# A change to a kernel

A Trainium2 kernel in Tile for eight cores. Each change is traced through the code before it is run; then its result is given, and at the end why.

## The inputs

From the reference program:

~~~python
D_MODEL = 1024
BATCH = 1
SEQ = 512
DEPTH = 2
CHUNK = 64
Q_BLOCK = 128
EPS = 1e-6
ML_HEADS = 4
ML_HD = 256
ML_W = ML_HEADS * ML_HD
ML_CONV = 4
GLA_HEADS = 4
GLA_DK = 64
GLA_DV = 128
GLA_WK = GLA_HEADS * GLA_DK
GLA_W = GLA_HEADS * GLA_DV
GLA_RANK = 16
GLA_TAU = 16.0
DSA_HEADS = 4
DSA_HD = 128
DSA_W = DSA_HEADS * DSA_HD
IDX_HEADS = 8
IDX_DIM = 64
TOPK_MAX = 256
REL_BUCKETS = 32
REL_MAX_DIST = 128
D_MIX = ML_W + GLA_W + DSA_W
COLUMN_LAYOUT = (
    ('ml_q', ML_W), ('ml_k', ML_W), ('ml_v', ML_W), ('ml_o', ML_W), ('ml_z', ML_W),
    ('ml_i', ML_HEADS), ('ml_f', ML_HEADS),
    ('gla_q', GLA_WK), ('gla_k', GLA_WK), ('gla_v', GLA_W), ('gla_a', GLA_RANK), ('gla_r', GLA_W),
    ('dsa_q', DSA_W), ('dsa_k', DSA_W), ('dsa_v', DSA_W), ('dsa_z', DSA_W),
    ('idx_q', IDX_HEADS * IDX_DIM), ('idx_k', IDX_DIM), ('idx_w', IDX_HEADS),
)
N_IN = sum(width for _, width in COLUMN_LAYOUT)
kernel_name = 'hybrid_mlstm_gla_dsa_block'
def setup_float32(seed: int = 0) -> dict:
    key = jax.random.key(0)
    ks = jax.random.split(key, 16)
    f32 = jnp.float32
    def nrm(k, shape, scale):
        return jax.random.normal(k, shape, f32) * scale
    x = nrm(ks[0], (BATCH, SEQ, D_MODEL), 1.0)
    norm_g = 1.0 + nrm(ks[1], (DEPTH, D_MODEL), 0.02)
    w_in = nrm(ks[2], (DEPTH, D_MODEL, N_IN), D_MODEL ** -0.5)
    ml_conv_w = nrm(ks[3], (DEPTH, ML_CONV, 2 * ML_W), ML_CONV ** -0.5)
    ml_conv_b = nrm(ks[4], (DEPTH, 2 * ML_W), 0.02)
    ml_b_i = nrm(ks[5], (DEPTH, ML_HEADS), 0.1)
    ml_b_f = jnp.linspace(3.0, 6.0, ML_HEADS, dtype=f32)[None, :] + nrm(ks[6], (DEPTH, ML_HEADS), 0.1)
    ml_norm_g = 1.0 + nrm(ks[7], (DEPTH, ML_W), 0.02)
    gla_w_a = nrm(ks[8], (DEPTH, GLA_RANK, GLA_WK), GLA_RANK ** -0.5)
    gla_b_a = nrm(ks[9], (DEPTH, GLA_WK), 0.02)
    gla_norm_g = 1.0 + nrm(ks[10], (DEPTH, GLA_W), 0.02)
    dsa_q_g = 1.0 + nrm(ks[11], (DEPTH, DSA_HD), 0.02)
    dsa_k_g = 1.0 + nrm(ks[12], (DEPTH, DSA_HD), 0.02)
    w_out = nrm(ks[13], (DEPTH, D_MIX, D_MODEL), D_MIX ** -0.5)
    rel_bias = nrm(ks[14], (REL_BUCKETS, DSA_HEADS), 0.2)
    return {'x': x, 'norm_g': norm_g, 'w_in': w_in, 'ml_conv_w': ml_conv_w, 'ml_conv_b': ml_conv_b,
            'ml_b_i': ml_b_i, 'ml_b_f': ml_b_f, 'ml_norm_g': ml_norm_g, 'gla_w_a': gla_w_a,
            'gla_b_a': gla_b_a, 'gla_norm_g': gla_norm_g, 'dsa_q_g': dsa_q_g, 'dsa_k_g': dsa_k_g,
            'w_out': w_out, 'rel_bias': rel_bias}
def setup_float32(seed=0):
    import zlib
    import numpy as np
    out = dict(_drawn_inputs(seed))
    spreads = {}
    factors = {'ml_conv_b': 7.647,
     'ml_b_i': 64.0,
     'ml_norm_g': 4.67,
     'gla_b_a': 8.0,
     'gla_norm_g': 7.009,
     'dsa_q_g': 8.0,
     'dsa_k_g': 8.0,
     'rel_bias': 19.316}
    for name, (base, spread) in spreads.items():
        noise = np.random.default_rng([zlib.crc32(name.encode()), seed]).standard_normal(out[name].shape)
        drawn = base * np.exp(spread * noise) if base else spread * noise
        out[name] = jnp.asarray(drawn.astype(out[name].dtype))
    for name, factor in factors.items():
        out[name] = (out[name] * factor).astype(out[name].dtype)
    return out
def setup_inputs():
    return {k: jnp.asarray(v).astype(jnp.bfloat16) for k, v in setup_float32(0).items()}
~~~

## The kernel

This version passes the check below. Parts that the changes do not touch are left out, as marked.

~~~python
import math
import numpy as np
import ml_dtypes
from concourse import mybir, bass
ACT = mybir.ActivationFunctionType
ALU = mybir.AluOpType
AX = mybir.AxisListType
bf = mybir.dt.bfloat16
f32 = mybir.dt.float32
EPS = 1e-6
G8 = [list(range(8))]
OFF = {}
# ... lines 13 to 18 left out
    OFF[_n] = _o
    _o += _w
ML = dict(q=0, k=256, v=512, o=768, z=1024, i=1280, f=1281, dk=1282, dv=1410)
GD = dict(iq=0, ik=512, iw=576, gq=584, gk=648, gv=712, gr=840, ga=968, dq=984, dz=1496)
# ... lines 23 to 53 left out
def kernel(tc, ins, outs):
    nc = tc.nc
    V, S, P, T, SY = nc.vector, nc.scalar, nc.gpsimd, nc.tensor, nc.sync
    pid = nc.partition_id()
    hd = pid % 4
# ... lines 59 to 61 left out
    c_idf = nc.inline_tensor(np.eye(128, dtype=np.float32), name="c_idf")
# ... lines 63 to 72 left out
    with tc.sbuf_pool(name="sb", bufs=1) as sp, tc.psum_pool(name="ps", bufs=1) as pp, tc.tile_pool(name="dr", bufs=1, space=bass.MemoryType.DRAM) as dp:
        def mm(shape=(128, 512)):
            return pp.tile(list(shape), f32, name="mm", tag="mm", bufs=4)
        def tp(shape=(128, 512)):
            return pp.tile(list(shape), bf, name="tp", tag="tp", bufs=2)
        def ac(shape=(128, 512)):
            return pp.tile(list(shape), f32, name="ac", tag="ac", bufs=2)
        def tpf(shape=(128, 512)):
            return pp.tile(list(shape), f32, name="tpf", tag="tp", bufs=2)
        pools = [sp]
        def st(shape, dt=f32, name=None, **kw):
            return pools[-1].tile(list(shape), dt, name=name, **kw)
        def keep(shape, dt=f32, name=None, **kw):
            return sp.tile(list(shape), dt, name=name, tag=name, **kw)
        def local(fn, nm, *a):
            with tc.sbuf_pool(name=nm, bufs=1, reuse_waits="tile") as q:
                pools.append(q)
                fn(*a)
                pools.pop()
        xs = st([128, 4, 1024], bf, "xs", tag="big")
        xv = ins["x"][0].rearrange("(n p) d -> p n d", p=128)
        idb = st([128, 128], bf, "idb")
# ... lines 95 to 122 stand in the diff
        P.memset(mhalf[:], -0.5)
        W = [st([128, 8, WCOLS], bf, f"W{l}") for l in range(2)]
        wo = [st([128, 16, 128], bf, f"wo{l}") for l in range(2)]
        ysA = st([128, 512], bf, "ysA")
        ysB = st([128, 512], bf, "ysB")
        kvs = st([128, 1024], bf, "kvs")
# ... lines 129 to 136 stand in the diff
            P.tensor_scalar(out, in_, 1.0 / n, EPS, ALU.mult, ALU.add)
            P.tensor_tensor(out=out, in0=out, in1=mhalf[: out.shape[0], : out.shape[1]], op=ALU.pow)
        rs = st([128, 4], f32, "rs")
        hrs = st([128, 4], f32, "hrs")
        rs2 = st([128, 4], f32, "rs2")
        rsh = st([128, 4], f32, "rsh")
# ... lines 143 to 193 stand in the diff
        def load(l, dst, src, n):
            wv = ins["w_in"][l].rearrange("(k p) c -> p k c", p=128)
            return W[l][:, :, dst:dst + n], wv[:, :, src]
        def ml_loads(l):
            def ld(nm):
                o, i = load(l, ML[nm], bass.ds(hd * 256 + OFF["ml_" + nm], 256), 256)
                SY.dma_start(out=o, in_=i)
            c = Ctx()
            for nm, col in (("dk", "dsa_k"), ("dv", "dsa_v")):
                o, i = load(l, ML[nm], bass.ds(hd * 128 + OFF[col], 128), 128)
# ... lines 204 to 222 stand in the diff
            SY.dma_start(out=c.g[:], in_=ins["ml_norm_g"][l][bass.ds(hd * 256, 256)].rearrange("(d p) -> p d", p=128))
            return c
        def gd_loads(l, c, part):
            def small(o, i):
                SY.dma_start(out=o, in_=i)
            def head(nm, col, n):
                o, i = load(l, GD[nm], bass.ds(hd * n + OFF[col], n), n)
# ... lines 230 to 252 left out
            else:
                for nm in ("z", "q"):
                    o, i = load(l, GD["d" + nm], slice(OFF["dsa_" + nm], OFF["dsa_" + nm] + 512), 512)
                    SY.dma_start(out=o, in_=i)
        def wo_loads(l):
            cs = bass.ds(pid * 128, 128)
            w = ins["w_out"][l]
            for a in range(2):
                SY.dma_start(out=wo[l][:, 8 * a:8 * a + 8, :], in_=w[1024 * a:1024 * a + 1024, cs].rearrange("(k p) c -> p k c", p=128))
        def proj(c, w, ct):
# ... lines 263 to 269 stand in the diff
        def ml1(l, c):
# ... lines 271 to 307 stand in the diff
            V.tensor_copy(biff[:], c.bif[:])
            c.gf = gf = st([128, 2], f32, "gf")
            V.tensor_copy(gf[:], c.g[:])
# ... lines 311 to 346 stand in the diff
                V.scalar_tensor_tensor(qk[:], th[:], 1.0, cv[:], ALU.add, ALU.mult)
                c.qk[ct] = qk
            def pa_(n):
                pa = mm()
                for k in range(8):
                    T.matmul(pa[:], lhsT=X[k][:, n * 128:(n + 1) * 128], rhs=w[:, k, 512:1024], start=k == 0, stop=k == 7)
                S.activation(c.vt[:, n, 0:256], pa[:, 0:256], ACT.Copy, scale=rs[:, n:n + 1])
                S.activation(c.to[:, n, :], pa[:, 256:512], ACT.Tanh, scale=hrs[:, n:n + 1])
# ... lines 355 to 361 left out
            def gate0():
                V.tensor_scalar(li[:], ifc[:, 0, :], biff[:, 0:1], None, ALU.add)
                V.tensor_scalar(xf[:], ifc[:, 1, :], biff[:, 1:2], None, ALU.add)
                S.activation(t1[:], xf[:], ACT.Abs)
                S.activation(t1[:], t1[:], ACT.Exp, scale=-1.0)
                S.activation(t1[:], t1[:], ACT.Ln, bias=1.0)
                lf = c.lf
                V.scalar_tensor_tensor(lf[:, 0:4], xf[:], 0.0, t1[:], ALU.min, ALU.subtract)
                V.tensor_copy(lf[:, 5:6], lf[:, 0:1])
                V.tensor_tensor(lf[:, 6:7], lf[:, 0:1], lf[:, 1:2], ALU.add)
                V.tensor_tensor(lf[:, 7:8], lf[:, 6:7], lf[:, 2:3], ALU.add)
            def gate1():
                lf = c.lf
                Fp = tpf((128, 4))
                T.matmul(Fp[:], lhsT=trif, rhs=lf[:, 0:4], start=True, stop=False)
                T.matmul(Fp[:], lhsT=onesf[:], rhs=lf[:, 4:8], start=False, stop=True)
                V.tensor_copy(Fs[:], Fp[:])
                V.tensor_tensor(a[:], li[:], Fs[:], ALU.subtract)
                V.tensor_copy(ab[:], a[:].unsqueeze(2).to_broadcast([128, 4, 128]))
            def gate2():
                Ap = tpf()
                for n in range(4):
                    T.matmul(Ap[:, n * 128:(n + 1) * 128], lhsT=ab[:, n, :], rhs=idf[:], start=True, stop=True)
                Mb = st([128, 4, 128], f32, "Mb")
                c.Mf = Mb[:].rearrange("p a b -> p (a b)")
                V.tensor_tensor_scan(c.Mf, Ap[:], zer[:].to_broadcast([128, 512]), 0.0, ALU.max, ALU.max)
                c.Md = st([128, 4, 128], f32, "Md")
                V.tensor_tensor(c.Md[:], Mb[:], mskf.unsqueeze(1).to_broadcast([128, 4, 128]), ALU.add)
                mx = st([128, 4, 128], f32, "mx")
                V.tensor_tensor(mx[:], Mb[:], idf[:].unsqueeze(1).to_broadcast([128, 4, 128]), ALU.mult)
                Mc = st([128, 4], f32, "Mc")
                V.tensor_reduce(Mc[:], mx[:], AX.X, ALU.add)
# ... lines 394 to 412 stand in the diff
            ml3(c)
        def ml_qk(c):
            c.Wt = []
            for i in range(4):
                n = 512 - 128 * i
                E = st([128, n], f32, f"E{i}", tag=f"E{i}")
                S.activation(E[:, 0:128], c.Md[:, i, :], ACT.Exp, scale=-1.0, bias=c.a[:, i:i + 1])
# ... lines 420 to 427 left out
        def ml3(c):
            Wt = c.Wt
            w4 = st([128, 4, 256], f32, "w4", tag="w4")
# ... lines 431 to 434 left out
            for n in range(4):
                ps = mm()
                for i in range(n + 1):
                    T.matmul(ps[:, 0:257], lhsT=Wt[i][:, 128 * (n - i):128 * (n - i) + 128], rhs=c.vt[:, i, 0:257], start=i == 0, stop=i == n)
# ... lines 439 to 455 stand in the diff
            V.tensor_scalar(ysB[:], pts[1][:], c.gf[:, 1:2], None, ALU.mult)
        def gd1(l, c):
# ... lines 458 to 478 stand in the diff
            S.activation(sgn[:], pw[:], ACT.Sign)
            dsg = st([128, 8, 128], bf, "dsg")
            V.tensor_tensor(dsg[:], idb[:].unsqueeze(1).to_broadcast([128, 8, 128]), sgn[:].unsqueeze(2).to_broadcast([128, 8, 128]), ALU.mult)
            iqT = st([128, 4, 128], bf, "iqT")
            for q2 in range(2):
                ps = mm((128, 256))
                for q in range(2):
                    for k in range(8):
# ... lines 487 to 492 stand in the diff
                pr = slice(64 * (h % 2), 64 * (h % 2) + 64)
                T.matmul(qs[h][:], lhsT=iqT[pr, h // 2, :], rhs=ikT[pr, :], start=True, stop=True)
                rh = st([128, 512], bf, "rh", tag="rh", bufs=4)
                if h % 2 == 0:
                    S.activation(rh[:], qs[h][:], ACT.Relu, scale=aiw[:, h:h + 1])
# ... lines 498 to 506 left out
            def vra(n, k0=0, k1=8):
                if k0 == 0:
                    vp[n] = tpf()
                for k in range(k0, k1):
                    T.matmul(vp[n][:, 0:272], lhsT=X[k][:, n * 128:(n + 1) * 128], rhs=w[:, k, GD["gv"]:GD["gv"] + 272], start=k == 0, stop=k == 7)
            def vra_out(n):
                ps = vp[n]
                S.activation(c.at[:, n, :], ps[:, 256:272], ACT.Copy, scale=rs[:, n:n + 1])
# ... lines 515 to 534 stand in the diff
            sm = st([128, 512], f32, "sm")
            q = st([128, 8], f32, "qst")
            V.scalar_tensor_tensor(sm[:], sc[:], 1.0, radm[:], ALU.mult, ALU.mult, accum_out=q[:, 0:1])
            sn = st([128, 512], f32, "sn")
            P.tensor_tensor(out=sn[:], in0=sm[:], in1=admT[:, 0:512], op=ALU.add)
# ... lines 540 to 546 left out
            V.scalar_tensor_tensor(q[:, 5:6], q[:, 4:5], rowc[:, 2:3], q[:, 1:2], ALU.mult, ALU.add)
            V.reciprocal(q[:, 7:8], q[:, 6:7])
            V.tensor_scalar(c.s[:], sn[:], q[:, 5:6], q[:, 7:8], ALU.add, ALU.mult)
        def bias_stores():
            SY.dma_start(out=scr[:].rearrange("(p f) -> p f", p=128), in_=bsb[:].rearrange("p a b -> p (a b)"))
            skew = scr[127:127 + 128 * 2559].rearrange("(p f) -> p f", f=2559)
            for h in range(4):
# ... lines 554 to 566 stand in the diff
            P.tensor_tensor(out=c.tr[:], in0=c.tr[:], in1=c.rr[:], op=ALU.mult)
            P.tensor_tensor(out=c.rr[:], in0=c.rr[:], in1=c.tr[:], op=ALU.add)
            pat = tp()
            for n in range(4):
                T.transpose(pat[0:16, n * 128:(n + 1) * 128], c.at[:, n, :], idb[:])
            aT = st([16, 512], bf, "aT")
            S.activation(aT[:], pat[0:16, :], ACT.Copy)
# ... lines 574 to 595 left out
            pq = mm()
# ... lines 597 to 646 left out
            V.tensor_tensor(qkI[:], pq[:].rearrange("p (a b) -> p a b", a=4), Ex[:], ALU.mult)
        def gd3(l, c, kvr):
            uu, pe_, gv, rr, smf, cc8, ju, qkI = c.uu, c.pe, c.gv, c.rr, c.smf, c.cc8, c.ju, c.qkI
            L = []
            def logits(h):
                ps = mm()
# ... lines 653 to 670 stand in the diff
            V.tensor_scalar(cc8[:, 2:3], cc8[:, 1:2], 7.0, None, ALU.min)
            j8 = st([128, 8], f32, "j8")
            V.scalar_tensor_tensor(j8[:], io8[:, 0:8], cc8[:, 2:3], m8[:], ALU.is_equal, ALU.mult, accum_out=cc8[:, 3:4])
            mneg = st([128, 512], bf, "mneg")
# ... lines 675 to 680 stand in the diff
            kBt = st([128, 4, 64], bf, "kBt")
            S.activation(kBt[:].rearrange("p a b -> p (a b)"), ptb[:, 0:256], ACT.Copy)
            sps = tpf()
            for n in range(3):
                T.matmul(sps[0:64, n * 128:(n + 1) * 128], lhsT=kBt[:, n, :], rhs=gv[:, n, :], start=True, stop=True)
# ... lines 686 to 692 stand in the diff
            yd = st([128, 4, 128], bf, "yd")
# ... lines 694 to 700 left out
            pts = {}
# ... lines 702 to 705 left out
            def trp(h):
                pts[h] = tp()
                for n in range(4):
                    T.transpose(pts[h][:, n * 128:(n + 1) * 128], Pm[h][:, n * 128:(n + 1) * 128], idb[:])
            def cpt(h):
                V.tensor_copy(PT[h][:], pts[h][:])
            def pv(h):
                for n in range(4):
# ... lines 714 to 728 stand in the diff
            cpt(0)
            for n in range(4):
                on = o[:, n * 128:(n + 1) * 128]
                T.matmul(on, lhsT=AT[:, n, :], rhs=gv[:, n, :], start=True, stop=n == 0)
                if n > 0:
                    T.matmul(on, lhsT=qkB[0:64, n, :], rhs=Sb[:, n - 1, :], start=False, stop=True)
# ... lines 735 to 757 left out
            for n in range(4):
                V.scalar_tensor_tensor(yg[:, n, :], o[:, n * 128:(n + 1) * 128], sso[:, n:n + 1], rr[:, n, :], ALU.mult, ALU.mult)
                T.transpose(pty[:, n * 128:(n + 1) * 128], yg[:, n, :], idb[:])
            S.activation(ysB[:], pty[:], ACT.Copy, scale=smf[:, 1:2])
        admT = st([128, 1024], bf, "admT")
        rowc = st([128, 4], f32, "rowc")
        io8 = st([128, 10], f32, "io8")
        gown = st([128, 1], bf, "gown")
# ... lines 766 to 772 stand in the diff
                if body is not None:
                    body()
                cc.wait_inc(cc.sems[0], inc, acquire=[dst[:]])
        def const_loads():
            SY.dma_start(out=trm[:], in_=c_tri[:, :])
            SY.dma_start(out=admT[:], in_=c_adm[bass.ds(hd * 128, 128), :])
            SY.dma_start(out=rowc[:], in_=c_row[bass.ds(hd * 128, 128), :])
            SY.dma_start(out=io8[:], in_=c_io[:, :])
# ... lines 781 to 788 left out
        for l in range(2):
            c = ctx[l][1]
            with tc.If(pid < 4) as cond:
                if l == 0:
                    ctx[0][0] = ml_loads(0)
                    const_loads()
                local(ml1, f"ml1_{l}", l, ctx[l][0])
# ... lines 796 to 806 stand in the diff
                    gd_loads(1, c, 3)
                with tc.manual_schedule(engines=GE):
                    local(gd1, f"gd1_{l}", l, c)
            kvr = st([128, 8, 1024], bf, "kvr", tag="big")
            def second():
                with tc.If(pid < 4) as cond:
                    if l == 0:
                        ctx[1][0] = ml_loads(1)
                    local(ml2, f"ml2_{l}", l, ctx[l][0])
                with cond.Else():
                    with tc.manual_schedule(engines=GE):
# ... lines 818 to 828 left out
            yA = st([128, 8, 512], bf, "yA", tag="yA")
            yB = st([128, 8, 512], bf, "yB", tag="yB")
            with tc.collective(replica_groups=G8, shared_outs=[yA[:], yB[:]], sems=2) as cc:
                pat_ = "R p f -> S p R f"
                ia = cc.remote_dma_broadcast_einops(yA[:], ysA[:], remote_sem=cc.sems[0], repeat=pat_)
                ib = cc.remote_dma_broadcast_einops(yB[:], ysB[:], remote_sem=cc.sems[1], repeat=pat_)
                cc.wait_inc(cc.sems[0], ia, acquire=[yA[:]])
# ... lines 836 to 841 stand in the diff
                    gd_loads(1, ctx[1][1], 1)
                wo_loads(1)
                ps = mm()
                for h in range(4):
                    T.matmul(ps[:], lhsT=wo[0][:, 2 * h, :], rhs=yA[:, h, :], start=h == 0, stop=False)
                    T.matmul(ps[:], lhsT=wo[0][:, 12 + h, :], rhs=yA[:, 4:8, h * 128:(h + 1) * 128], start=False, stop=False)
# ... lines 848 to 854 left out
                sq = st([128, 512], bf, "sq")
# ... lines 856 to 867 left out
                X = [rxx[:, k, 0:512] for k in range(8)]
                Xall = rxx[:, :, 0:512]
            else:
                pq = [mm((128, 256)) for _ in range(2)]
                for n in range(4):
                    o = pq[n // 2][:, (n % 2) * 128:(n % 2) * 128 + 128]
                    sl = slice(n * 128, (n + 1) * 128)
                    if n % 2 == 0:
                        T.matmul(pq[n // 2][:], lhsT=zerb[:, 0:128], rhs=onesb[:, 0:256], start=True, stop=False)
                    for h in range(4):
                        T.matmul(o, lhsT=yA[:, h, sl], rhs=wo[1][:, 2 * h, :], start=False, stop=False)
                        T.matmul(o, lhsT=yA[:, 4 + n, h * 128:(h + 1) * 128], rhs=wo[1][:, 12 + h, :], start=False, stop=False)
                    T.matmul(o, lhsT=x1[:, sl], rhs=idf[:], start=False, stop=False)
# ... lines 881 to 898 stand in the diff
                        )
        region.__exit__(None, None, None)
~~~

## The check

Each version is built for the chip and then run in the instruction-level simulator with its race detector on. The run must end, and the outputs must be finite and agree with the reference within bounds. A version can fail by a data race, a semaphore race, a deadlock, NaN or inf, wrong values, a read of memory that it has not written, or a refusal by the build. The simulator fills memory that was never written with NaN and refuses most reads of bytes that still belong to an earlier tile. Tile gives a tile its slot at its first write; tiles of one tag take their slots in the order in which the code first writes them, while other ready work may be reordered; a deadlock over slots is found when the kernel is built. The race detector takes semaphore waits and drains, with what follows from them, as order. Queue order serves between TensorE's matmuls and transposes, except in the row-tile case below; on another engine it does not order a compute instruction's write after an earlier compute instruction's read, whatever the distance. It also counts as data races, when nothing orders them, two engines on one PSUM bank and 32-partition quadrant, reads included; two matmuls from different row tiles of one tiling mode into one bank and quadrant; and two Pool instructions in which different Q7 cores both read or both write the same 16 partitions, the cores being counted from each operand's start partition. A wait on an engine's compute instruction covers its earlier compute instructions. Most reads of SBUF or PSUM bytes last written under another tensor's name are refused, padding included.

## Change 1, to the kernel above

~~~diff
--- before.py
+++ after.py
@@ -95,28 +95,27 @@
         S.dma_start(out=idb[:], in_=c_idb[:, :])
         for n in range(4):
             SY.dma_start(out=xs[:, n, :], in_=xv[:, n, :])
+        zer = st([128, 1], f32, "zer")
+        V.memset(zer[:], 0.0)
+        biasT = st([128, 4, 512], bf, "biasT")
+        V.memset(biasT[:, 0, :], 0.0)
+        scra = st([128, 1], f32, "scra")
+        S.activation(scra[:], zer[:], ACT.Tanh)
         ohs = st([32, 640], bf, "ohs")
         rbs = st([32, 4], bf, "rbs")
+        g0 = st([128, 8], bf, "g0")
+        idf = st([128, 128], f32, "idf")
+        S.dma_start(out=g0[:], in_=ins["norm_g"][0].rearrange("(k p) -> p k", p=128))
         S.dma_start(out=ohs[:], in_=c_oh[:, bass.ds(384 - hd * 128, 640)])
         S.dma_start(out=rbs[:], in_=ins["rel_bias"][:, :])
-        g0 = st([128, 8], bf, "g0")
-        S.dma_start(out=g0[:], in_=ins["norm_g"][0].rearrange("(k p) -> p k", p=128))
-        idf = st([128, 128], f32, "idf")
-        S.dma_start(out=idf[:], in_=c_idf[:, :])
         trm = st([128, 256], f32, "trm")
         trif, mskf = trm[:, 0:128], trm[:, 128:256]
-        biasT = st([128, 4, 512], bf, "biasT")
-        V.memset(biasT[:, 0, :], 0.0)
-        zer = st([128, 1], f32, "zer")
-        V.memset(zer[:], 0.0)
-        scra = st([128, 1], f32, "scra")
-        S.activation(scra[:], zer[:], ACT.Tanh)
         onesf = st([128, 128], f32, "onesf")
         V.memset(onesf[:], 1.0)
         onesb = st([1, 512], bf, "onesb")
-        V.memset(onesb[:], 1.0)
+        P.memset(onesb[:], 1.0)
         zerb = st([1, 128], bf, "zerb")
-        V.memset(zerb[:], 0.0)
+        P.memset(zerb[:], 0.0)
         onecol = st([128, 1], bf, "onecol")
         V.memset(onecol[:], 1.0)
         mhalf = st([128, 4], f32, "mhalf")
@@ -129,8 +128,9 @@
         P.memset(kvs[:], 0.0)
         scr = dp.tile([128 * 2560], bf, name="scr")
         g0f = st([128, 8], f32, "g0f")
-        def warm_pe(k):
-            ps = mm()
+        def warm_pe(k, ps=None):
+            if ps is None:
+                ps = mm()
             for _ in range(k):
                 T.matmul(ps[:], lhsT=biasT[:, 0, 0:128], rhs=biasT[:, 0, :], start=True, stop=True)
         def rsq(out, in_, n):
@@ -143,51 +143,51 @@
         rbc = st([128, 512], f32, "rbc")
         PE = mybir.EngineType.PE
         POOL = mybir.EngineType.Pool
+        def rs_vec():
+            V.tensor_scalar(hrs[:], rs[:], 0.5, None, ALU.mult)
+            V.tensor_tensor(rs2[:], rs[:], rs[:], ALU.mult)
+            V.tensor_scalar(rsh[:], rs2[:], 0.5, None, ALU.mult)
         def rs_small(l):
             if l == 1:
                 V.tensor_reduce(ss[:], rxx_[0][:, :, 512:520].rearrange("p r (a t) -> p t r a", a=2), AX.XY, ALU.add)
-            rsq(rs[:], ss[:], 1024.0)
-            V.tensor_scalar(hrs[:], rs[:], 0.5, None, ALU.mult)
-            V.tensor_tensor(rs2[:], rs[:], rs[:], ALU.mult)
-            V.tensor_scalar(rsh[:], rs2[:], 0.5, None, ALU.mult)
+                rsq(rs[:], ss[:], 1024.0)
+                rs_vec()
         def rs_spread(ps):
             rb4 = st([128, 4, 128], f32, "rb4")
             V.tensor_copy(rb4[:], rs[:].unsqueeze(2).to_broadcast([128, 4, 128]))
             for n in range(4):
                 T.matmul(ps[:, n * 128:(n + 1) * 128], lhsT=rb4[:, n, :], rhs=idf[:], start=True, stop=True)
-        PRE = tc.manual_schedule(engines={PE, mybir.EngineType.DVE, mybir.EngineType.Activation})
-        PRE.__enter__()
-        warm_pe(6)
         rb128 = st([32, 4, 128], bf, "rb128")
-        V.tensor_copy(rb128[:], rbs[:].unsqueeze(2).to_broadcast([32, 4, 128]))
         bsb = st([128, 4, 640], bf, "bsb", tag="yB")
         ss = st([128, 4], f32, "ss")
         sqj = st([128, 1024], bf, "sqj", tag="yA")
+        sqd = st([128, 1024], bf, "sqd", tag="tr")
+        xg0 = st([128, 8, 512], bf, "xg0", tag="X")
+        PRE = tc.manual_schedule(engines={PE, mybir.EngineType.DVE, mybir.EngineType.Activation})
+        PRE.__enter__()
+        wps = ac()
+        warm_pe(5, wps)
         def sq(n):
             S.activation(sqj[:], xs[:, n, :], ACT.Square, accum_out=ss[:, n:n + 1])
-        pr = ac()
-        for h in range(4):
-            ps = mm()
-            T.matmul(ps[:], lhsT=rb128[:, h, :], rhs=ohs[:, 0:512], start=True, stop=True)
-            S.activation(bsb[:, h, 0:512], ps[:], ACT.Copy)
-            T.matmul(pr[:, h * 128:(h + 1) * 128], lhsT=rb128[:, h, :], rhs=ohs[:, 512:640], start=True, stop=True)
-        S.activation(bsb[:, :, 512:640], pr[:].rearrange("p (a b) -> p a b", a=4), ACT.Copy)
-        V.tensor_copy(g0f[:], g0[:])
-        sq(0)
-        xg0 = st([128, 8, 512], bf, "xg0", tag="X")
-        pts = [pp.tile([128, 512], bf, name="xt", tag=tg, bufs=nb) for tg, nb in (("mm", 4),) * 4 + (("tp", 2),) * 2 + (("ac", 2),) * 2]
+        pts = [pp.tile([128, 2, 512], bf, name="xt", tag="mm", bufs=4) for _ in range(4)]
         for n in range(4):
             for k in range(8):
-                T.transpose(pts[k][:, n * 128:(n + 1) * 128], xs[:, n, k * 128:(k + 1) * 128], idb[:])
+                T.transpose(pts[k // 2][:, k % 2, n * 128:(n + 1) * 128], xs[:, n, k * 128:(k + 1) * 128], idb[:])
+            if n < 3:
+                warm_pe(2, wps)
+        sq(0)
+        sq(1)
+        V.tensor_copy(g0f[:], g0[:])
+        V.scalar_tensor_tensor(sqd[:], xs[:, 2, :], 1.0, xs[:, 2, :], ALU.mult, ALU.mult, accum_out=ss[:, 2:3])
+        sq(3)
         for k in range(8):
             if k % 3 == 1:
-                S.activation(xg0[:, k, :], pts[k][:], ACT.Copy, scale=g0f[:, k:k + 1])
+                S.activation(xg0[:, k, :], pts[k // 2][:, k % 2, :], ACT.Copy, scale=g0f[:, k:k + 1])
             else:
-                V.tensor_scalar(xg0[:, k, :], pts[k][:], g0f[:, k:k + 1], None, ALU.mult)
-        sq(1)
-        sq(2)
-        sqd = st([128, 1024], bf, "sqd", tag="tr")
-        V.scalar_tensor_tensor(sqd[:], xs[:, 3, :], 1.0, xs[:, 3, :], ALU.mult, ALU.mult, accum_out=ss[:, 3:4])
+                V.tensor_scalar(xg0[:, k, :], pts[k // 2][:, k % 2, :], g0f[:, k:k + 1], None, ALU.mult)
+        warm_pe(6, wps)
+        rsq(rs[:], ss[:], 1024.0)
+        rs_vec()
         PRE.__exit__(None, None, None)
         X = [xg0[:, k, :] for k in range(8)]
         Xall = xg0[:, :, :]
@@ -204,19 +204,21 @@
                 SY.dma_start(out=o, in_=i)
             c.cw = st([128, 4, 4], bf, f"cw{l}")
             c.cb = st([128, 4], bf, f"cb{l}")
-            ld("k")
+            if l == 0:
+                SY.dma_start(out=idf[:], in_=c_idf[:, :])
+            for m in ("i", "f"):
+                o, i = load(l, ML[m], bass.ds(hd + OFF["ml_" + m], 1), 1)
+                SY.dma_start(out=o, in_=i)
+            ld("z")
             for a in range(2):
                 SY.dma_start(out=c.cb[:, 2 * a:2 * a + 2], in_=ins["ml_conv_b"][l][bass.ds(hd * 256 + a * 1024, 256)].rearrange("(d p) -> p d", p=128))
                 for d in range(2):
                     SY.dma_start(out=c.cw[:, a * 2 + d, :], in_=ins["ml_conv_w"][l][:, bass.ds(hd * 256 + a * 1024 + d * 128, 128)].rearrange("j p -> p j"))
-            ld("q")
-            ld("z")
-            for m in ("i", "f"):
-                o, i = load(l, ML[m], bass.ds(hd + OFF["ml_" + m], 1), 1)
-                SY.dma_start(out=o, in_=i)
             c.bif = st([128, 2], bf, f"bif{l}")
             SY.dma_start(out=c.bif[:, 0:1], in_=ins["ml_b_i"][l:l + 1, bass.ds(hd, 1)].partition_broadcast(128))
             SY.dma_start(out=c.bif[:, 1:2], in_=ins["ml_b_f"][l:l + 1, bass.ds(hd, 1)].partition_broadcast(128))
+            ld("k")
+            ld("q")
             for nm in ("v", "o"):
                 ld(nm)
             c.g = st([128, 2], bf, f"mlg{l}")
@@ -263,7 +265,7 @@
             ps = mm()
             for k in range(8):
                 T.matmul(ps[:], lhsT=w[:, k, ct * 128:(ct + 1) * 128], rhs=X[k], start=k == 0, stop=k == 7)
-            pre = keep([128, 515], bf, f"pre{ct}")
+            pre = st([128, 515], bf, f"pre{ct}")
             V.memset(pre[:, 0:3], 0.0)
             V.tensor_tensor(pre[:, 3:515], ps[:], rbc[:], ALU.mult)
             c.pres[ct] = pre
@@ -271,37 +273,47 @@
             w = W[l]
             c.pres = {}
             rs_small(l)
+            c.zz = keep([128, 4, 256], f32, "zz")
+            c.ifc = keep([128, 2, 4], f32, "ifc")
+            c.dg = keep([128, 16, 128], bf, "dg")
+            cwf = st([128, 16], f32, f"cwf{l}")
+            P.tensor_copy(cwf[:], c.cw[:].rearrange("p a j -> p (a j)"))
             kf = st([128, 4, 128], f32, "kf")
             ssk = st([128, 4], f32, "ssk")
             jk = st([128, 128], bf, "jk")
             for n in range(4):
-                if n % 2 == 0:
-                    pkv = ac()
-                ps = pkv[:, (n % 2) * 256:(n % 2) * 256 + 256]
+                ps = mm((128, 256))
                 for k in range(8):
-                    T.matmul(ps, lhsT=X[k][:, n * 128:(n + 1) * 128], rhs=w[:, k, ML["dk"]:ML["dk"] + 256], start=k == 0, stop=k == 7)
+                    T.matmul(ps[:], lhsT=X[k][:, n * 128:(n + 1) * 128], rhs=w[:, k, ML["dk"]:ML["dk"] + 256], start=k == 0, stop=k == 7)
                 S.activation(jk[:], ps[:, 0:128], ACT.Square, scale=rs[:, n:n + 1], accum_out=ssk[:, n:n + 1])
                 S.activation(kf[:, n, :], ps[:, 0:128], ACT.Copy, scale=rs[:, n:n + 1])
-                S.activation(kvs[:, 512 + n * 128:640 + n * 128], ps[:, 128:256], ACT.Copy, scale=rs[:, n:n + 1])
+                V.tensor_scalar(kvs[:, 512 + n * 128:640 + n * 128], ps[:, 128:256], rs[:, n:n + 1], None, ALU.mult)
             rsq(ssk[:], ssk[:], 128.0)
             kn = st([128, 4, 128], bf, "kn")
             P.tensor_tensor(out=kn[:], in0=kf[:], in1=ssk[:].unsqueeze(2).to_broadcast([128, 4, 128]), op=ALU.mult)
-            pr = mm()
+            for a in range(16):
+                P.tensor_scalar(c.dg[:, a, :], idb[:], cwf[:, a:a + 1], None, ALU.mult)
+            def pb_(n):
+                pb = mm()
+                for k in range(8):
+                    T.matmul(pb[:, 0:258], lhsT=X[k][:, n * 128:(n + 1) * 128], rhs=w[:, k, 1024:1282], start=k == 0, stop=k == 7)
+                V.tensor_scalar(c.ifc[:, :, n], pb[:, 256:258], rs[:, n:n + 1], None, ALU.mult)
+                tz = st([128, 256], f32, "tz", tag="tz", bufs=2)
+                S.activation(tz[:], pb[:, 0:256], ACT.Tanh, scale=hrs[:, n:n + 1])
+                V.scalar_tensor_tensor(c.zz[:, n, :], tz[:], 1.0, pb[:, 0:256], ALU.add, ALU.mult)
+            pr = ac()
             rs_spread(pr)
             S.activation(rbc[:], pr[:], ACT.Copy)
-            proj(c, w, 2)
-            proj(c, w, 3)
+            pb_(0)
+            pb_(1)
+            pb_(2)
             pt = tp()
             for n in range(4):
                 T.transpose(pt[:, n * 128:(n + 1) * 128], kn[:, n, :], idb[:])
             S.activation(kvs[:, 0:512], pt[:], ACT.Copy)
+            pb_(3)
         def ml2(l, c):
             w = W[l]
-            cwf = st([128, 16], f32, f"cwf{l}")
-            V.tensor_copy(cwf[:], c.cw[:].rearrange("p a j -> p (a j)"))
-            dg = st([128, 8, 128], bf, "dg")
-            for a in range(8):
-                V.tensor_scalar(dg[:, a, :], idb[:], cwf[:, a:a + 1], None, ALU.mult)
             cbf = st([128, 4], f32, f"cbf{l}")
             V.tensor_copy(cbf[:], c.cb[:])
             biff = st([128, 2], f32, "biff")
@@ -311,36 +323,19 @@
             c.vt = st([128, 4, 258], bf, "vt")
             V.memset(c.vt[:, :, 256:258], 1.0)
             c.to = st([128, 4, 256], f32, "to")
-            c.zz = st([128, 4, 256], f32, "zz")
             c.lf = st([128, 8], f32, "lf")
             V.memset(c.lf[:, 4:5], 0.0)
-            ifc = st([128, 2, 4], f32, "ifc")
+            ifc = c.ifc
             c.qk = [None] * 4
-            def pb_(n):
-                pb = mm()
-                for k in range(8):
-                    T.matmul(pb[:, 0:258], lhsT=X[k][:, n * 128:(n + 1) * 128], rhs=w[:, k, 1024:1282], start=k == 0, stop=k == 7)
-                V.tensor_scalar(ifc[:, :, n], pb[:, 256:258], rs[:, n:n + 1], None, ALU.mult)
-                tz = st([128, 256], f32, "tz", tag="tz", bufs=2)
-                S.activation(tz[:], pb[:, 0:256], ACT.Tanh, scale=hrs[:, n:n + 1])
-                V.scalar_tensor_tensor(c.zz[:, n, :], tz[:], 1.0, pb[:, 0:256], ALU.add, ALU.mult)
             def conv_pe(ct):
                 cp = ac()
                 for j in range(4):
-                    T.matmul(cp[:], lhsT=dg[:, ct * 4 + j, :], rhs=c.pres[ct][:, j:j + 512], start=j == 0, stop=j == 3)
+                    T.matmul(cp[:], lhsT=c.dg[:, ct * 4 + j, :], rhs=c.pres[ct][:, j:j + 512], start=j == 0, stop=j == 3)
                 cv = st([128, 512], f32, "cvp", tag="cv", bufs=2)
-                S.activation(cv[:], cp[:], ACT.Identity, bias=cbf[:, ct:ct + 1])
-                th = st([128, 512], f32, "th", tag="th", bufs=2)
-                S.activation(th[:], cv[:], ACT.Tanh, scale=0.5)
-                qk = st([128, 512], bf, f"qk{ct}")
-                V.scalar_tensor_tensor(qk[:], th[:], 1.0, cv[:], ALU.add, ALU.mult)
-                c.qk[ct] = qk
-            def conv(ct):
-                pre = c.pres[ct]
-                cv = st([128, 512], f32, "cv", tag="cv", bufs=2)
-                V.tensor_scalar(cv[:], pre[:, 0:512], cwf[:, ct * 4:ct * 4 + 1], cbf[:, ct:ct + 1], ALU.mult, ALU.add)
-                for j in range(1, 4):
-                    V.scalar_tensor_tensor(cv[:], pre[:, j:j + 512], cwf[:, ct * 4 + j:ct * 4 + j + 1], cv[:], ALU.mult, ALU.add)
+                if ct % 2 == 0:
+                    S.activation(cv[:], cp[:], ACT.Identity, bias=cbf[:, ct:ct + 1])
+                else:
+                    V.tensor_scalar(cv[:], cp[:], cbf[:, ct:ct + 1], None, ALU.add)
                 th = st([128, 512], f32, "th", tag="th", bufs=2)
                 S.activation(th[:], cv[:], ACT.Tanh, scale=0.5)
                 qk = st([128, 512], bf, f"qk{ct}")
@@ -394,19 +389,19 @@
                 V.tensor_tensor(Mc[:], Mc[:], Fs[:], ALU.add)
                 c.fl = st([128, 4], f32, "fl")
                 S.activation(c.fl[:], Mc[:], ACT.Exp, scale=-1.0)
+            gate0()
+            proj(c, w, 2)
+            proj(c, w, 3)
+            gate1()
             proj(c, w, 0)
+            conv_pe(2)
+            gate2()
             proj(c, w, 1)
-            conv(2)
-            for n in range(4):
-                pb_(n)
-            gate0()
-            conv(3)
+            conv_pe(3)
+            pa_(0)
             conv_pe(0)
-            pa_(0)
+            pa_(1)
             conv_pe(1)
-            gate1()
-            pa_(1)
-            gate2()
             pa_(2)
             ml_qk(c)
             pa_(3)
@@ -439,17 +434,21 @@
                 V.tensor_copy(den[:, n:n + 1], ps[:, 256:257])
                 V.scalar_tensor_tensor(w4[:, n, :], c.to[:, n, :], 1.0, ps[:, 0:256], ALU.add, ALU.mult)
                 S.activation(junk[:], w4[:, n, :], ACT.Square, accum_out=ssr[:, n:n + 1])
+                P.tensor_tensor(out=c.zz[:, n, :], in0=c.zz[:, n, :], in1=w4[:, n, :], op=ALU.mult)
             t2 = st([128, 4], f32, "t2", tag="t2")
             V.scalar_tensor_tensor(fl[:], den[:], -1.0, fl[:], ALU.mult, ALU.max)
             V.tensor_tensor(den[:], den[:], fl[:], ALU.max)
             V.scalar_tensor_tensor(den[:], den[:], 4.0 * EPS, den[:], ALU.mult, ALU.mult)
             V.scalar_tensor_tensor(t2[:], ssr[:], 1.0 / 256.0, den[:], ALU.mult, ALU.add)
             P.tensor_tensor(out=t2[:], in0=t2[:], in1=mhalf[:], op=ALU.pow)
-            V.tensor_tensor(t2[:], t2[:], hrs[:], ALU.mult)
+            P.tensor_tensor(out=t2[:], in0=t2[:], in1=hrs[:], op=ALU.mult)
             yb = st([128, 4, 256], bf, "yb", tag="yb")
             pts = [tp(), tp()]
             for n in range(4):
-                V.scalar_tensor_tensor(yb[:, n, :], w4[:, n, :], t2[:, n:n + 1], c.zz[:, n, :], ALU.mult, ALU.mult)
+                if n % 2 == 0:
+                    V.tensor_scalar(yb[:, n, :], c.zz[:, n, :], t2[:, n:n + 1], None, ALU.mult)
+                else:
+                    S.activation(yb[:, n, :], c.zz[:, n, :], ACT.Copy, scale=t2[:, n:n + 1])
                 for d in range(2):
                     T.transpose(pts[d][:, n * 128:(n + 1) * 128], yb[:, n, d * 128:(d + 1) * 128], idb[:])
             S.activation(ysA[:], pts[0][:], ACT.Copy, scale=c.gf[:, 0:1])
@@ -458,21 +457,31 @@
             w = W[l]
             c.xo = keep([128, 8, 128], bf, "xo")
             ikk = st([128, 8, 128], bf, "ikk")
-            for a in range(2):
-                V.tensor_copy(ikk[:, :, a * 64:(a + 1) * 64], w[:, :, GD["ik"]:GD["ik"] + 64])
+            rs_small(l)
+            P.tensor_copy(ikk[:, :, 0:64], w[:, :, GD["ik"]:GD["ik"] + 64])
+            V.tensor_copy(ikk[:, :, 64:128], w[:, :, GD["ik"]:GD["ik"] + 64])
+            V.tensor_copy(c.xo[:], Xall[:, :, bass.ds(hd * 128, 128)])
+            c.ro = keep([128, 2], f32, "ro")
+            V.tensor_copy(c.ro[:, 0:1], rs[:, bass.ds(hd, 1)])
+            V.tensor_copy(c.ro[:, 1:2], hrs[:, bass.ds(hd, 1)])
+            rb4 = st([128, 4, 128], f32, "rb4")
+            V.tensor_copy(rb4[:], rs[:].unsqueeze(2).to_broadcast([128, 4, 128]))
+            if l == 0:
+                br = ac()
+                for h in range(4):
+                    ps = (tpf, tpf, ac, mm)[h]()
+                    T.matmul(ps[:], lhsT=rb128[:, h, :], rhs=ohs[:, 0:512], start=True, stop=True)
+                    S.activation(bsb[:, h, 0:512], ps[:], ACT.Copy)
+                    T.matmul(br[:, h * 128:(h + 1) * 128], lhsT=rb128[:, h, :], rhs=ohs[:, 512:640], start=True, stop=True)
+                S.activation(bsb[:, :, 512:640], br[:].rearrange("p (a b) -> p a b", a=4), ACT.Copy)
             ps = mm()
             for k in range(8):
                 T.matmul(ps[:], lhsT=ikk[:, k, :], rhs=X[k], start=k == 0, stop=k == 7)
-            V.tensor_copy(c.xo[:], Xall[:, :, bass.ds(hd * 128, 128)])
             ikT = st([128, 512], bf, "ikT")
-            S.activation(ikT[:], ps[:], ACT.Copy)
+            V.tensor_copy(ikT[:], ps[:])
             pw = ac((128, 8))
             for k in range(8):
                 T.matmul(pw[:], lhsT=c.xo[:, k, :], rhs=w[:, k, GD["iw"]:GD["iw"] + 8], start=k == 0, stop=k == 7)
-            rs_small(l)
-            c.ro = keep([128, 2], f32, "ro")
-            V.tensor_copy(c.ro[:, 0:1], rs[:, bass.ds(hd, 1)])
-            V.tensor_copy(c.ro[:, 1:2], hrs[:, bass.ds(hd, 1)])
             aiw = st([128, 8], f32, "aiw")
             sgn = st([128, 8], bf, "sgn")
             S.activation(aiw[:], pw[:], ACT.Abs)
@@ -487,6 +496,11 @@
                         o = GD["iq"] + (q2 * 2 + q) * 128
                         T.matmul(ps[:, q * 128:(q + 1) * 128], lhsT=w[:, k, o:o + 128], rhs=c.xo[:, k, :], start=k == 0, stop=k == 7)
                 S.activation(iqT[:, 2 * q2:2 * q2 + 2, :].rearrange("p a b -> p (a b)"), ps[:], ACT.Copy)
+            pr = ac()
+            for n in range(4):
+                T.matmul(pr[:, n * 128:(n + 1) * 128], lhsT=rb4[:, n, :], rhs=idf[:], start=True, stop=True)
+            radm = st([128, 512], f32, "radm")
+            V.tensor_tensor(radm[:], pr[:], admT[:, 512:1024], ALU.mult)
             qs, rhs_, vp = {}, {}, {}
             def score(h):
                 qs[h] = mm()
@@ -515,20 +529,19 @@
                 S.activation(c.gv[:, n, :], ps[:, 0:128], ACT.Copy, scale=rs2[:, n:n + 1])
                 S.activation(c.tr[:, n, :], ps[:, 128:256], ACT.Tanh, scale=hrs[:, n:n + 1])
                 S.activation(c.rr[:, n, :], ps[:, 128:256], ACT.Copy)
-            pr = ac()
-            rb4 = st([128, 4, 128], f32, "rb4")
-            V.tensor_copy(rb4[:], rs[:].unsqueeze(2).to_broadcast([128, 4, 128]))
             for h in range(3):
                 score(h)
-            for n in range(4):
-                T.matmul(pr[:, n * 128:(n + 1) * 128], lhsT=rb4[:, n, :], rhs=idf[:], start=True, stop=True)
             sc = ac()
-            radm = st([128, 512], f32, "radm")
             for h in range(8):
                 accum(h)
                 if h + 3 < 8:
                     score(h + 3)
-            V.tensor_tensor(radm[:], pr[:], admT[:, 512:1024], ALU.mult)
+            c.smf = smf = keep([128, 4], f32, "smf")
+            c.gqk = gqk = keep([128, 1], f32, "gqk")
+            c.nba = nba = keep([128, 1], f32, "nba")
+            P.tensor_copy(smf[:], c.small[:])
+            P.tensor_scalar(gqk[:], smf[:, 2:3], smf[:, 3:4], 128.0 ** -0.5, ALU.mult, ALU.mult)
+            P.tensor_scalar(nba[:], smf[:, 0:1], -1.0, None, ALU.mult)
             for n in range(4):
                 vra(n)
                 vra_out(n)
@@ -554,13 +567,7 @@
                 SY.dma_start(out=biasT[:, h, :], in_=skew[:, h * 640:h * 640 + 512])
         def gd2(l, c):
             w = W[l]
-            smf = keep([128, 4], f32, "smf")
-            P.tensor_copy(smf[:], c.small[:])
-            gqk = st([128, 1], f32, "gqk")
-            P.tensor_scalar(gqk[:], smf[:, 2:3], smf[:, 3:4], 128.0 ** -0.5, ALU.mult, ALU.mult)
-            nba = st([128, 1], f32, "nba")
-            P.tensor_scalar(nba[:], smf[:, 0:1], -1.0, None, ALU.mult)
-            c.smf = smf
+            smf, gqk, nba = c.smf, c.gqk, c.nba
             s = c.s
             c.uu = uu = keep([128, 512], f32, "uu")
             P.tensor_scalar(uu[:], s[:], -1.0, 2.0 ** NR + 1.0, ALU.mult, ALU.add)
@@ -653,18 +660,15 @@
                 L.append(ps)
                 T.matmul(ps[:], lhsT=c.qT[:, h, :], rhs=kvr[:, h, 0:512], start=True, stop=False)
                 T.matmul(ps[:], lhsT=idb[:], rhs=biasT[:, h, :], start=False, stop=False)
-            logits(0)
+            for h in range(3):
+                logits(h)
             pk = tpf()
             T.matmul(pk[0:64, :], lhsT=idb[64:128, 64:128], rhs=qkI[64:128, :, :], start=True, stop=True)
             qkB = st([128, 4, 128], bf, "qkB")
             P.tensor_tensor(out=qkB[:], in0=qkI[:], in1=pe_[:, 0, :].unsqueeze(2).to_broadcast([128, 4, 128]), op=ALU.mult)
             kI = st([64, 4, 128], bf, "kI")
             S.activation(kI[:].rearrange("p a b -> p (a b)"), pk[0:64, :], ACT.Copy)
-            for h in range(1, 4):
-                logits(h)
-            A = ac()
-            for n in range(4):
-                T.matmul(A[:, n * 128:(n + 1) * 128], lhsT=kI[:, n, :], rhs=qkI[0:64, n, :], start=True, stop=True)
+            logits(3)
             V.tensor_scalar(cc8[:, 1:2], cc8[:, 0:1], 128.0, 0.0, ALU.subtract, ALU.max)
             m8 = st([128, 8], f32, "m8")
             V.max(m8[:], ju[:])
@@ -675,6 +679,9 @@
             V.tensor_scalar(mneg[:], uu[:], cc8[:, 3:4], NEG, ALU.is_gt, ALU.mult)
             for h in range(4):
                 T.matmul(L[h][:], lhsT=idb[:], rhs=mneg[:], start=False, stop=True)
+            A = ac()
+            for n in range(4):
+                T.matmul(A[:, n * 128:(n + 1) * 128], lhsT=kI[:, n, :], rhs=qkI[0:64, n, :], start=True, stop=True)
             ptb = tp()
             for n in range(4):
                 T.transpose(ptb[:, n * 64:(n + 1) * 64], qkB[64:128, n, :], idb[64:128, 64:128])
@@ -686,7 +693,7 @@
             Sf = st([64, 3, 128], f32, "Sf")
             S.activation(Sf[:].rearrange("p a b -> p (a b)"), sps[0:64, 0:384], ACT.Copy)
             AT = st([128, 4, 128], bf, "AT")
-            V.tensor_tensor(AT[:], A[:].rearrange("p (a b) -> p a b", a=4), trif.unsqueeze(1).to_broadcast([128, 4, 128]), ALU.mult)
+            ATop = lambda: V.tensor_tensor(AT[:], A[:].rearrange("p (a b) -> p a b", a=4), trif.unsqueeze(1).to_broadcast([128, 4, 128]), ALU.mult)
             nmx = st([128, 4], f32, "nmx")
             smx = st([128, 4], f32, "smx")
             cf = st([128, 4], f32, "cf")
@@ -714,15 +721,18 @@
                     T.matmul(po[:, h * 128:(h + 1) * 128], lhsT=PT[h][:, n * 128:(n + 1) * 128], rhs=kvr[:, h, 512 + n * 128:640 + n * 128], start=n == 0, stop=n == 3)
             def sqo(n):
                 S.activation(jg[:], o[:, n * 128:(n + 1) * 128], ACT.Square, scale=rs[:, n:n + 1], accum_out=sso[:, n:n + 1])
+            Sb = st([64, 3, 128], bf, "Sb")
+            Sx = st([64, 128], f32, "Sx")
+            for n in (1, 2):
+                P.tensor_scalar(Sx[:], Sf[:, n - 1, :], pe_[0:64, 1, n:n + 1], None, ALU.mult)
+                P.tensor_tensor(out=Sf[:, n, :], in0=Sf[:, n, :], in1=Sx[:], op=ALU.add)
+            P.tensor_copy(Sb[:], Sf[:])
             mx(0)
             ex(0)
+            ATop()
             mx(1)
             ex(1)
-            V.scalar_tensor_tensor(Sf[:, 1, :], Sf[:, 0, :], pe_[0:64, 1, 1:2], Sf[:, 1, :], ALU.mult, ALU.add)
             mx(2)
-            V.scalar_tensor_tensor(Sf[:, 2, :], Sf[:, 1, :], pe_[0:64, 1, 2:3], Sf[:, 2, :], ALU.mult, ALU.add)
-            Sb = st([64, 3, 128], bf, "Sb")
-            S.activation(Sb[:].rearrange("p a b -> p (a b)"), Sf[:].rearrange("p a b -> p (a b)"), ACT.Copy)
             trp(0)
             ex(2)
             mx(3)
@@ -766,7 +776,8 @@
         gownf = st([128, 1], f32, "gownf")
         x1 = st([128, 512], f32, "x1")
         xsl = st([128, 4, 128], bf, "xsl")
-        V.tensor_copy(xsl[:], xs[:, :, bass.ds(pid * 128, 128)])
+        P.tensor_copy(xsl[:], xs[:, :, bass.ds(pid * 128, 128)])
+        P.tensor_copy(rb128[:], rbs[:].unsqueeze(2).to_broadcast([32, 4, 128]))
         def gather(dst, src, body=None):
             with tc.collective(replica_groups=G8, shared_outs=[dst[:]], sems=1) as cc:
                 inc = cc.remote_dma_broadcast_einops(dst[:], src, remote_sem=cc.sems[0], repeat="R p f -> S p R f")
@@ -796,11 +807,12 @@
             with cond.Else():
                 if l == 0:
                     gd_loads(0, c, 0)
+                    SY.dma_start(out=idf[:], in_=c_idf[:, :])
+                    const_loads()
                     gd_loads(0, c, 1)
-                    const_loads()
                     gd_loads(0, c, 2)
+                    gd_loads(0, c, 3)
                     bias_stores()
-                    gd_loads(0, c, 3)
                 else:
                     after(rxx_[0])
                     gd_loads(1, c, 2)
@@ -836,6 +848,7 @@
                 cc.wait_inc(cc.sems[1], ib, acquire=[yB[:]])
             if l == 0:
                 V.tensor_copy(gownf[:], gown[:])
+            warm_pe(12)
             if l == 0:
                 with tc.If(pid >= 4):
                     after(yB)
@@ -881,18 +894,24 @@
                 warm_pe(4)
                 ob = st([128, 512], bf, "ob")
                 fo = st([128, 4, 8, 128], bf, "fo", tag="big")
+                fin = [st([128, 8, 256], bf, f"fin{q}", tag=("yA", "yB")[q]) for q in range(2)]
+                with tc.collective(replica_groups=G8, shared_outs=[fin[0][:], fin[1][:]], sems=2) as cc:
+                    incs = []
+                    for q in range(2):
+                        for n in (2 * q, 2 * q + 1):
+                            o = pq[q][:, (n % 2) * 128:(n % 2) * 128 + 128]
+                            sl = slice(n * 128, (n + 1) * 128)
+                            for h in range(4):
+                                T.matmul(o, lhsT=yB[:, h, sl], rhs=wo[1][:, 2 * h + 1, :], start=False, stop=False)
+                                T.matmul(o, lhsT=yB[:, 4 + h, sl], rhs=wo[1][:, 8 + h, :], start=False, stop=h == 3 and n % 2 == 1)
+                        V.tensor_copy(ob[:, q * 256:(q + 1) * 256], pq[q][:])
+                    for q in range(2):
+                        incs.append(cc.remote_dma_broadcast_einops(fin[q][:], ob[:, q * 256:(q + 1) * 256], remote_sem=cc.sems[q], repeat="R p f -> S p R f"))
+                    for q in range(2):
+                        cc.wait_inc(cc.sems[q], incs[q], acquire=[fin[q][:]])
                 for q in range(2):
                     for n in (2 * q, 2 * q + 1):
-                        o = pq[q][:, (n % 2) * 128:(n % 2) * 128 + 128]
-                        sl = slice(n * 128, (n + 1) * 128)
-                        for h in range(4):
-                            T.matmul(o, lhsT=yB[:, h, sl], rhs=wo[1][:, 2 * h + 1, :], start=False, stop=False)
-                            T.matmul(o, lhsT=yB[:, 4 + h, sl], rhs=wo[1][:, 8 + h, :], start=False, stop=h == 3 and n % 2 == 1)
-                    V.tensor_copy(ob[:, q * 256:(q + 1) * 256], pq[q][:])
-                    fin = st([128, 8, 256], bf, f"fin{q}", tag=("yA", "yB")[q])
-                    gather(fin, ob[:, q * 256:(q + 1) * 256])
-                    for n in (2 * q, 2 * q + 1):
-                        V.tensor_copy(fo[:, n], fin[:, :, (n % 2) * 128:(n % 2) * 128 + 128])
+                        V.tensor_copy(fo[:, n], fin[q][:, :, (n % 2) * 128:(n % 2) * 128 + 128])
                         (SY if n % 2 == 0 else S).dma_start(
                             out=outs[0][0, n * 128:(n + 1) * 128, :],
                             in_=fo[:, n].rearrange("p r c -> p (r c)"),
~~~

### Trace

1. Hunks in order.
 - 95: `zer`, `biasT`, `scra` and `g0` move up; `onesb` and `zerb` memsets go to Pool; the `idf` load leaves.
 - 129: `warm_pe` takes a given PSUM tile.
 - 143: `rs_small` acts only for l == 1. The prologue uses `wps` (tag "ac") and four [128, 2, 512] bf16 tiles (tag "mm"). The `rb128` copy and the `bsb` writes leave.
 - 204: `idf` loads in `ml_loads(0)`; the load order changes.
 - 263/271/311/394: `pre` becomes local; `zz`, `ifc` and `dg` are kept; `pb_` moves to ml1 and the four projections to ml2.
 - 439: `zz` is multiplied by `w4` on Pool, and `yb` is split between V and S.
 - 458/487/515: gd1 gets `rs_small` and `radm` early, the `bsb` matmuls and copies, `smf`, `gqk` and `nba`.
 - 554 to 714: gd2 and gd3 are reordered; the Sf recurrence goes to Pool.
 - 766: `xsl` and `rb128` on Pool.
 - 796: order of the Else-branch loads around `bias_stores()`.
 - 836: `warm_pe(12)`.
 - 881: one collective with two semaphores.

2. Prologue PSUM. A `[128, 2, 512]` bf16 tile is 2·512·2 = 2048 bytes, exactly one bank, so four fill tag "mm". `wps` takes one of the two "ac" slots. The transposes for k = 0 and k = 1 share bank 0 at column offsets 0 and 512; each covers 128 aligned columns. They never accumulate, so the cleared bits cost nothing.

3. Does sharing a bank bring a collision? For k = 0 the reader is `V.tensor_scalar`, for k = 1 it is `S.activation(... scale=g0f[:, k:k + 1])`, both on `pts[0]`. The Trainium skill's PSUM page says that two engines reading one bank and quadrant collide, even on disjoint columns. Both accesses are to one tile, and Tile serialises any same-bank pair of two engines within a tensor. That closes it. The last pair, k = 6 (V) and k = 7 (S) on `pts[3]`, is covered likewise.

4. Is `ss` complete before `rsq`? Column 0 comes from `sq(0)`, 1 from `sq(1)`, 2 from the V instruction with `accum_out=ss[:, 2:3]`, 3 from `sq(3)`. All four precede `rsq(rs[:], ss[:], 1024.0)`. `mhalf` is memset on Pool earlier. `rs_vec` then writes `hrs`, `rs2`, `rsh`. With l == 0, `rs_small` adds nothing, and with l == 1 it recomputes all of them. Every rs value has a writer.

5. `idf`: who writes it before a read? The prologue uses only `idb`. Cores 0 to 3 run `SY.dma_start(out=idf[:], in_=c_idf[:, :])` in `ml_loads(0)`, ahead of ml1's `rs_spread`; cores 4 to 7 run the same line in the Else, ahead of gd1's `lhsT=rb4[:, n, :], rhs=idf[:]`. Each core takes one path, and the final `rhs=idf[:]` comes later.

6. `rb128`: written by `P.tensor_copy(rb128[:], rbs[:]...)` before the layer loop, from `rbs`, loaded in the first hunk. The readers in gd1 follow it in program order.

7. `bsb`: the prologue no longer writes it. Its only printed writers are `S.activation(bsb[:, h, 0:512], ps[:], ACT.Copy)` for h = 0..3 and `S.activation(bsb[:, :, 512:640], br[:]...)`, in gd1 under `if l == 0`. Its reader is in `bias_stores`: `SY.dma_start(out=scr[:]..., in_=bsb[:]...)`. Which comes first? The Else branch reads `gd_loads(0, c, 2)`, `gd_loads(0, c, 3)`, `bias_stores()`, and only afterwards `local(gd1, f"gd1_{l}", l, c)`.

8. Is `bias_stores` deferred in any way? Its body issues `SY.dma_start` at once, then four skewed reads of `scr` into `biasT[:, h, :]`. It takes no callback, and the call is not inside gd1. Tile draws its dependencies in program order, so the DMA is traced with no earlier writer of `bsb`, and gd1's S writes become writes after that read. No reordering turns this into read-after-write. At l = 0 the store covers 4·640 bf16 values per partition, none of them written. Nor has an earlier tile filled "yB" with valid data under the name `bsb`: the name `yB` is first written after the second If.

9. Consequences: `scr` would receive never-written bytes, `biasT` would take them, and gd3's `rhs=biasT[:, h, :]` would add them to the logits. The unwritten read in the store comes before all of that. In the old text the writes to `bsb` stood in the prologue, before the call, and nothing replaces that order. The left-out lines could hold no writer that the moved lines would need; none is assumed.

10. ml side. `c.dg` is written 16 times on Pool in ml1 from `cwf`, and read in ml2 as `c.dg[:, ct * 4 + j, :]`, largest index 15. `c.ifc[:, :, n]` is filled for n = 0..3 before `gate0`. `pre` is written by `proj(c, w, 2)` before `conv_pe(2)`, and likewise for 3, 0 and 1, inside the ml2 pool. Kept space grows by 4096 + 4096 + 32 bytes less four `pre` tiles of 1030, about 4 KiB; the total cannot be formed from the printed lines.

11. ml3: `P.tensor_tensor(out=c.zz..., in1=w4...)` touches SBUF only, so the bar on PSUM for Pool does not concern it. The factor `t2` is applied later, and the product w4·zz·t2 is unchanged.

12. gd1 PSUM at l = 0: `br` holds one "ac" slot while h = 2 takes the other and is drained by S; `br` is drained before `pw = ac((128, 8))`. Tags "tp" and "mm" supply the rest, so no slot cycle shows.

13. gd3: with `A = ac()` after the mask matmuls, `ATop()` runs after `ex(0)` and before the `AT` matmuls. The Pool recurrence is Sf[1] += Sf[0]·pe[1], then Sf[2] += Sf[1]·pe[2], on 64 partitions of SBUF, the same as the removed V lines.

14. Final collective: `fin[0]` and `fin[1]` use tags "yA" and "yB". `fin[1]` is acquired while the `yB` matmuls are traced after the collective opens; whether the collective orders its remote write after those reads on all cores depends on unseen builder behaviour. It is met long after step 8 in any case.

15. Forecast: step 7 is certain on every schedule for cores 4 to 7, at layer 0. The bias store should be the first failure, as a read of a tile that nothing has written. A builder that objects to a slotless tile would only report the same fault earlier; the stray values downstream come second.

Verdict before the run: it reads memory that it has not written, or goes out of bounds (chance of passing: 4 in 100).

### Result

The version read memory that it had not written, or went out of bounds.

~~~text
concourse.bass_interp.WorkerFailure: Worker process crashed during simulation: 5 (exit code 1), 6 (exit code 1), 7 (exit code 1), 8 (exit code 1)
Worker 5 raised RuntimeError: Attempt to read data for sbuf tensor bsb_156 (id: 35) accessed memory that's uninitialized
(The other workers' errors are in this exception's `raised`, and on stderr.)
~~~

## Trying a fix

Steps 7 and 8 found it: `bsb_156` is the tile `bsb`, read by `bias_stores()` ahead of its writers in `gd1`. Workers 5 to 8 fit cores 4 to 7, which take the Else arm. The call must follow `gd1`, as `rb128` and the moved copies can then stay.

~~~diff
--- before.py
+++ after.py
@@ -813,5 +813,4 @@
                     gd_loads(0, c, 2)
                     gd_loads(0, c, 3)
-                    bias_stores()
                 else:
                     after(rxx_[0])
@@ -820,4 +819,6 @@
                 with tc.manual_schedule(engines=GE):
                     local(gd1, f"gd1_{l}", l, c)
+                if l == 0:
+                    bias_stores()
             kvr = st([128, 8, 1024], bf, "kvr", tag="big")
             def second():
~~~

All five ScalarE copies, which fill the 640 columns of each of four heads, are now traced before the store, so Tile makes the DMA wait for them. `biasT` is filled before `gd3` reads it, and `bsb` still ends before `yB` takes the tag. No tile or space is added. The remaining risk is a fault that the crash hid, above all in the final collective, whose `yB` reads are traced after it opens. Chance of passing: 80 in 100.

The patched version passed the check.

The patched version passed in the simulator and was not run on a chip. The patch cures the fault: the DMA now waits for the data it reads, and the moved copies stay. It gives up tracing the store and the four `biasT` loads ahead of `gd1`. Another place for the call, which was not run, is inside `gd1` under `if l == 0`, after the copy into `bsb[:, :, 512:640]`. The other hunks passed together; none was tested alone.

## Why change 1 failed

Tile takes dependencies from the order in which the code issues accesses, which Tile's model gives; the refusal of unwritten bytes comes from the check's text. Before the change, the prologue's copies stood ahead of every call in the layer loop. The code settles that a chip would be harmed (not run): stale SBUF bytes would pass through `scr` into `biasT` and on into the logits.

The trace in hindsight. The forecast was right, by the true cause. Steps 7 and 8 decided it, and both hold.

Step 10 counts too few kept tiles in "Kept space grows by 4096 + 4096 + 32 bytes less four `pre` tiles of 1030, about 4 KiB": 8224 less 4120 is 4104 for those tiles, but `gqk` and `nba` also become kept, 4 bytes each, so 4112 before any padding. The conclusion stands.

Step 1 is false in moving "the four projections to ml2": only `proj(c, w, 2)` and `proj(c, w, 3)` move there from `ml1`, since `proj(c, w, 0)` and `proj(c, w, 1)` already stood in `ml2`. Nothing in the verdict rests on it.

Step 14 left the final collective open on unseen builder behaviour. The patched version has the same collective and passed, which settles the doubt for the simulator only.

To carry over. When a change moves a buffer's writes into a later function, find every call that reads the buffer and check that it is still issued after the new place, since Tile orders accesses as the code issues them.
